# Hybrid block: dilated attention plus gated delta recurrence over 1024 tokens

A Trainium2 kernel in Tile, and a series of changes to it. Each change is traced through the code, then its result is given.

The kernel normalises 1024 tokens and keeps them as fp16 high and low parts in `h_hi` and `h_lo`. Projections run as units of a `Feed`: weights are staged through `wst`, and `feed.tick` places projection steps between the steps of the main work on PE. One branch is rotary attention over three dilations. The other builds per-chunk matrices, solves and merges them, and carries a state `Sb` over 16 chunks of 64 tokens; gates, an output product and a final norm follow. PE keeps program order under `tc.manual_schedule(engines={nc.tensor.engine})`, while the remaining work, apart from a start phase in which `V` and `SC` keep program order too, is ordered by tracked dependencies and by the slots of each tag in SBUF and in the PSUM tags `mm`, `S`, `G` and `O`.

## The inputs

The reference program's inputs, by name, type and shape:

~~~text
x: float32 [1, 1024, 1024]
norm_w: float32 [1, 1024]
w_in: float32 [1, 1024, 9232]
conv_w: float32 [1, 4, 1536]
a_log: float32 [1, 8]
dt_bias: float32 [1, 8]
gdn_norm_w: float32 [1, 64]
w_up_a: float32 [1, 512, 1024]
w_up_b: float32 [1, 512, 1024]
w_out: float32 [1, 1024, 1024]
final_norm_w: float32 [1024]
~~~

## The kernel

This version passes the check below. Parts that the changes do not touch are left out, as marked.

~~~python
from contextlib import ExitStack
import numpy as np
import concourse.bass as bass
import concourse.tile as tile
from concourse import mybir
from concourse._compat import with_exitstack
F32 = mybir.dt.float32
F16 = mybir.dt.float16
BF16 = mybir.dt.bfloat16
AF = mybir.ActivationFunctionType
ALU = mybir.AluOpType
AX = mybir.AxisListType
PSUM = bass.MemoryType.PSUM
S = 1024
D = 1024
KT = 8
EPS = 1e-6
H_SCALE = 16.0
W_SCALE = 256.0
P_SCALE = 1.0 / (H_SCALE * W_SCALE)
NEG = -1.0e30
U_ATT = 0
U_GDN = 18
U_Z = 24
U_GATE = 28
N_UNITS = 36
RUNS = 32
SOLVE_LATER = 1500
FETCH = (8, 14)
ATT_LEAD = 8
ATT_PACE = (2, 2, 1)
ATT_PACE_LAST = (2, 1, 1)
V_LAG = 14
K_LAG = 4
Q_LAG = 10
PACE = (3, 2, 3)
OB_LAG = 12
MERGE_LAG = 1
T0 = 2
M_LAG = 12
def att_unit(g, hs, what):
    return U_ATT + (g * 2 + hs) * 3 + what
def gdn_unit(hb, what):
    return U_GDN + hb * 3 + what
@with_exitstack
def hybrid_block(ctx: ExitStack, tc: tile.TileContext, A, dbg=None):
    nc = tc.nc
    V, SC, PE, GP = nc.vector, nc.scalar, nc.tensor, nc.gpsimd
    def dump(name, ap):
        if dbg and name in dbg:
            nc.sync.dma_start(out=dbg[name], in_=ap)
    def STT(out, in0, scalar, in1, op0, op1, eng=None):
        (eng or V).scalar_tensor_tensor(out, in0, scalar, in1, op0=op0, op1=op1)
    def TT(out, in0, in1, op, eng=None):
        (eng or V).tensor_tensor(out, in0, in1, op)
    ctx.enter_context(tc.manual_schedule(engines={nc.tensor.engine}))
    base = ctx.enter_context(tc.tile_pool(name="base", bufs=1))
    ps = ctx.enter_context(tc.tile_pool(name="ps", bufs=1, space=PSUM))
    def bank(tag, bufs):
        return ps.tile([128, 512], F32, name=f"ps_{tag}", tag=tag, bufs=bufs)
    start = [ctx.enter_context(ExitStack()) for _ in range(2)]
    wst = ctx.enter_context(tc.tile_pool(name="wst", bufs=1))
    sp = start[0].enter_context(tc.tile_pool(name="start", bufs=1))
    spr = start[1].enter_context(tc.tile_pool(name="startr", bufs=1, side="right"))
    xt = sp.tile([128, 4, D], F32, name="xt")
    xs = {i: spr.tile([128, KT, 256], F32, name=f"xs{i}") for i in (2, 3)}
    nwr = spr.tile([128, D], F32, name="nwr")
    def load_xt(t, c):
        cs = slice(512 * c, 512 * c + 512)
        nc.sync.dma_start(out=xt[:, t, cs], in_=A["x"][t * 128:t * 128 + 128, cs])
    def load_x(i):
        for c in range(2):
            nc.sync.dma_start(out=xs[i][:, 4 * c:4 * c + 4], in_=A["xT"][i - 2, :, 4 * c:4 * c + 4])
    for c in range(2):
        load_xt(0, c)
    nc.sync.dma_start(out=nwr, in_=A["nwr"])
    cons = base.tile([128, A["cons"].shape[1]], F32, name="cons")
    nc.sync.dma_start(out=cons[:, :128 + KT], in_=A["cons"][:, :128 + KT])
    off = [0]
    def part(n):
        off[0] += n
        return cons[:, off[0] - n:off[0]]
# ... lines 83 to 94 left out
    hide_b = base.tile([128, 64], BF16, name="hide_b")
    ident_b = base.tile([128, 128], BF16, name="ident_b")
    cw = base.tile([128, 12, 4], F32, name="cw")
    epsc = base.tile([128, 1], F32, name="epsc")
    V.memset(epsc, EPS)
    onec = base.tile([128, 1], F32, name="onec")
    V.memset(onec, 1.0)
    h_hi = base.tile([128, KT, S], F16, name="h_hi", tag="h_hi")
    h_lo = base.tile([128, KT, S], F16, name="h_lo", tag="h_lo")
    nw16 = base.tile([128, KT], F32, name="nw16")
    V.tensor_scalar(nw16, normw, H_SCALE, None, op0=ALU.mult)
    first = base.tile([128, 1], F32, name="first")
    SC.activation(first, epsc, AF.Sqrt)
    def load_w(src, c, n=256, eng=None):
        st = wst.tile([128, 4, n], F32, name="wstage", tag="wstage", bufs=2)
        (eng or nc.gpsimd).dma_start(out=st, in_=src[:, 4 * c:4 * c + 4])
        return st
    def w_hi(st, hi, c):
        SC.activation(hi[:, 4 * c:4 * c + 4], st, AF.Copy, scale=W_SCALE)
    def w_lo(st, hi, lo, c):
        STT(lo[:, 4 * c:4 * c + 4], st, W_SCALE, hi[:, 4 * c:4 * c + 4], ALU.mult, ALU.subtract)
    def unit_tiles():
        return [wst.tile([128, KT, 256], F16, name=n, tag=n, bufs=2) for n in ("whi", "wlo")]
    def mm3_steps(out, w, mov, ks=range(KT), first=True, last=True):
        wh, wl = w
        mh, ml = mov
# ... lines 121 to 127 left out
    def mm3(*a, **kw):
        for _ in mm3_steps(*a, **kw):
            pass
# ... lines 131 to 141 left out
    class Feed:
        def __init__(self):
            self.units, self.done, self.cur, self.late, self.now = [], set(), None, [], 0
            self.w, self.fetched = {}, []
        def add(self, name, src, gen):
            self.units.append((name, src, gen))
        def later(self, n, fn):
            self.late.append((self.now + n, fn))
        def split(self, st, hi, lo, c):
            w_hi(st, hi, c)
            w_lo(st, hi, lo, c)
        def fetch(self, src, tiles, at):
            for c in range(2):
                with tc.high_priority():
                    st = load_w(src, c)
                if at:
                    self.later(at[c], lambda st=st, c=c: self.split(st, *tiles, c))
                else:
                    self.split(st, *tiles, c)
        def prefetch(self, i, at):
            if i < len(self.units) and i not in self.w:
                self.w[i] = unit_tiles()
                self.fetch(self.units[i][1], self.w[i], at)
        def step(self):
# ... lines 166 to 183 left out
            return True
        def tick(self, n, limit=None):
            for _ in range(n):
                if limit in self.done or not self.step():
                    break
        def until(self, name):
            while name not in self.done:
                assert self.step()
        def run(self, main, limit=None):
            for n in main:
                self.tick(n, limit)
    feed = Feed()
    rr = base.tile([128, 8], F32, name="rr")
    diag = base.tile([128, 2, 128], F32, name="diag", tag="diag", bufs=1)
    def add_squares(i, acc, c):
        eng = GP
        for k in (4 * c, 4 * c + 2):
            dst = acc if k == 0 else sp.tile([128, 2, 256], F32, name="sq", tag="sq", bufs=2)
            SC.activation(dst, xs[i][:, k:k + 2], AF.Square)
            if k:
                TT(acc, acc, dst, ALU.add, eng)
        if c:
            TT(acc[:, 0], acc[:, 0], acc[:, 1], ALU.add, eng)
    def new_acc(i):
        return xt[:, i, 0:512].rearrange("p (a b) -> p a b", a=2)
    def rstd(i, acc):
        pr = bank("G", 2)
        for tt in range(2):
            PE.matmul(pr[:, tt:tt + 1], lhsT=acc[:, 0, tt * 128:tt * 128 + 128], rhs=ones[:, 0:1],
                      start=(tt == 0), stop=True, skip_group_check=True)
        r = rr[:, 2 * i:2 * i + 2]
        SC.activation(r, pr[:, 0:2], AF.Sqrt, bias=epsc, scale=1.0 / D)
        V.reciprocal(r, r)
        TT(diag, ident[:, None, :].to_broadcast([128, 2, 128]), r[:, :, None].to_broadcast([128, 2, 128]), ALU.mult)
    def spread(i):
        pb = bank("G", 2)
        PE.matmul(pb[:, :256], lhsT=ones, rhs=diag.rearrange("p a b -> p (a b)"), start=True, stop=True)
        return pb
    def scale_x(i, pb, c, eng=None):
        for k in range(4 * c, 4 * c + 4):
            x = xs[i][:, k]
            STT(x, x, nw16[:, k:k + 1], pb[:, :256], ALU.mult, ALU.mult, eng)
    def split_h(i, c, n=4):
        for k in range(4 * c, 4 * c + 4, n):
            x, hl = xs[i][:, k:k + n], [h[:, k:k + n, i * 256:i * 256 + 256] for h in (h_hi, h_lo)]
            SC.copy(hl[0], x)
            TT(hl[1], x, hl[0], ALU.subtract)
    def quarter(p, w, ct, i):
        cs, ts = slice(ct * 128, ct * 128 + 128), slice(i * 256, i * 256 + 256)
        mm3(p[:, i % 2 * 256:i % 2 * 256 + 256], (lambda k: w[0][:, k, cs], lambda k: w[1][:, k, cs]),
            (lambda k: h_hi[:, k, ts], lambda k: h_lo[:, k, ts]), first=(i % 2 == 0))
    def rstd_rows(t):
        for c in range(2):
            junk = sp.tile([128, 2, 256], F32, name="sq", tag="sq", bufs=2).rearrange("p a b -> p (a b)")
            SC.activation(junk, xt[:, t, 512 * c:512 * c + 512], AF.Square, accum_out=ss[:, 2 * t + c:2 * t + c + 1])
        s0, s1 = ss[:, 2 * t:2 * t + 1], ss[:, 2 * t + 1:2 * t + 2]
        SC.activation(s0, s0, AF.Identity, bias=epsc, scale=1.0 / D)
        SC.activation(s1, s1, AF.Sqrt, bias=s0, scale=1.0 / D)
        V.reciprocal(s1, s1)
    def scale_rows(t):
        for c in range(2):
            x, n = xt[:, t, 512 * c:512 * c + 512], nwr[:, 512 * c:512 * c + 512]
            STT(x, x, ss[:, 2 * t + 1:2 * t + 2], n, ALU.mult, ALU.mult)
    def turn_rows(t):
        pts = [bank("G", 2), bank("G", 2)]
        for k in range(KT):
            PE.transpose(pts[k // 4][:, k % 4 * 128:k % 4 * 128 + 128], xt[:, t, 128 * k:128 * k + 128], ident)
        return pts
    def split_rows(t, pts, cs=(0, 1)):
        for c in cs:
            p = pts[c].rearrange("p (k n) -> p k n", k=4)
            hi, lo = [h[:, 4 * c:4 * c + 4, t * 128:t * 128 + 128] for h in (h_hi, h_lo)]
            SC.activation(hi, p, AF.Copy, scale=H_SCALE)
            STT(lo, p, H_SCALE, hi, ALU.mult, ALU.subtract)
    def rows_product(ps_, w, t, c):
        ts = slice(t * 128, t * 128 + 128)
        for a, b in ((0, h_hi), (0, h_lo), (1, h_hi)):
            for ct in range(2):
                for k in range(4 * c, 4 * c + 4):
                    PE.matmul(ps_[ct][:, ts], lhsT=w[a][:, k, ct * 128:ct * 128 + 128], rhs=b[:, k, ts],
                              start=(a == 0 and b is h_hi and t == 0 and k == 0), stop=(a == 1 and k == KT - 1),
                              skip_group_check=True)
# ... lines 266 to 278 left out
    ss = base.tile([128, 8], F32, name="ss0")
    with tc.manual_schedule(engines={nc.vector.engine, nc.scalar.engine}):
# ... lines 281 to 338 left out
        V.tensor_copy(hide_b, hide64)
        V.tensor_copy(ident_b, ident)
        V.tensor_scalar(cw, convw, 0.5 * P_SCALE, None, op0=ALU.mult)
        q = [bank("mm", 3), bank("O", 1)]
        for ct in range(2):
            quarter(q[ct], wq, ct, 2)
    for e in reversed(start):
        e.close()
    o4 = ctx.enter_context(tc.tile_pool(name="o4", bufs=1))
    oT = {}
    def new_oT(br, ct, pool):
        oT[br, ct] = pool.tile([128, S], F32, name=f"oT{br}{ct}", tag=f"oT{br}", bufs=5)
    dram = {}
    for g in (1, 2):
        for hs in range(2):
            dram[g, hs] = tc.dram_tile([S, 264], F32, name=f"og{g}{hs}")
    kp_ = ctx.enter_context(ExitStack())
    kp = kp_.enter_context(tc.tile_pool(name="keys", bufs=1, side="right"))
    kT = [kp.tile([128, 16, 64], F32, name=f"kT{c}") for c in range(4)]
    att = ctx.enter_context(ExitStack())
    ap = att.enter_context(tc.tile_pool(name="att", bufs=1, side="right"))
    ropex = ctx.enter_context(ExitStack())
    ropex.enter_context(tc.tile_pool(name="gap", bufs=1)).tile([128, 512], F32, name="gap")
    rp = ropex.enter_context(tc.tile_pool(name="rope", bufs=1))
    tabs = rp.tile([128, 2, S], F32, name="tabs")
    nc.sync.dma_start(out=tabs, in_=A["tabs"])
    amask = ap.tile([128, 384], F32, name="amask")
    nc.sync.dma_start(out=amask, in_=A["amask"])
    DIL = (1, 4, 8)
    def rope_evict(p, ct, offset=None):
        with tc.high_priority(offset=offset):
            x = rp.tile([128, 512], F32, name="rx", tag=f"rx{ct}", bufs=2)
            SC.copy(x, p)
        return x
    def rope_half(g, pt, hf, ab, offset=0):
        d = DIL[g]
        ts = slice(hf * 512, hf * 512 + 512)
        with tc.high_priority(offset=offset):
            cos, sin = tabs[:, 0, ts], tabs[:, 1, ts]
            for n, (u, v, op) in (("A", (0, 1, ALU.subtract)), ("B", (1, 0, ALU.add))):
                t1 = rp.tile([128, 512], F32, name="rt1", tag="rt1", bufs=1)
                t2 = rp.tile([128, 512], F32, name="rt2", tag="rt2", bufs=1)
                TT(t1, ab[u], cos, ALU.mult)
                TT(t2, ab[v], sin, ALU.mult)
                o = rp.tile([128, 512], F32, name="ro", tag="ro", bufs=2)
                TT(o, t1, t2, op)
                ov = o.rearrange("p (n r) -> p r n", r=d)
                nn = 512 // d
                dst = [pt[n + x].rearrange("p (r n) -> p r n", r=d)[:, :, hf * nn:hf * nn + nn]
                       for x in "hl"]
                SC.copy(dst[0], ov)
                TT(dst[1], ov, dst[0], ALU.subtract)
    def rope_out(pt, pieces):
        with tc.high_priority():
            for name, dst in pieces:
                for hd in range(4):
                    for o in dst(hd):
                        nc.sync.dma_start(out=o, in_=pt[name][32 * hd:32 * hd + 32])
    def rope_tiles():
        return {n: rp.tile([128, S], F16, name=f"pc{n}", tag=f"pc{n}", bufs=1) for n in ("Ah", "Al", "Bh", "Bl")}
# ... lines 399 to 404 left out
                def out(p):
                    ab.append(rope_evict(p, len(ab)))
                    if len(ab) == 2:
                        rope_half(g, pt, hf, ab)
                        if hf == 1:
                            rope_out(pt, pieces)
# ... lines 411 to 413 left out
    def rope_first(g, ws, pieces):
        pts = [rope_tiles(), {}]
        for n in "AB":
            both = ap.tile([128, 2, S], F16, name=f"pk{n}", tag="Vh" if n == "A" else "Vl", bufs=2)
# ... lines 418 to 428 left out
    def qk_tiles():
        return (ap.tile([128, 4, S], F16, name="Qs", tag="Qs", bufs=2),
                ap.tile([128, 4, S], F16, name="Ks", tag="Ks", bufs=2),
                ap.tile([128, 2, S], F16, name="Kl", tag="Kl", bufs=2))
    def pieces_of(tiles, what):
        Q, K, Kl = tiles[:3]
        def qrow(base_even, base_odd):
            return lambda hd: [Q[b:b + 32, hd] for b in [base_even if hd % 2 == 0 else base_odd]]
# ... lines 437 to 444 left out
    def tok(g, h, k, j):
        if g == 0:
            return h[:, k, j * 128:j * 128 + 128]
        if g == 1:
            return h[:, k].rearrange("p (n r) -> p r n", r=4)[:, j // 2, 128 * (j % 2):128 * (j % 2) + 128]
        return h[:, k].rearrange("p (n r) -> p r n", r=8)[:, j]
    def v_unit(g, tiles):
        def gen(w):
            wh, wl = w
            Vh = ap.tile([128, 8, 256], F16, name="Vh", tag="Vh", bufs=2)
            Vl = ap.tile([128, 8, 256], F16, name="Vl", tag="Vl", bufs=2)
# ... lines 456 to 473 left out
    def att_run(g, hs, ts, pace):
# ... lines 475 to 477 left out
        def blocks(j):
            if g == 2:
                return [j]
            first = j == 0 if g == 0 else j % 2 == 0
            return [j] if first else [j - 1, j]
        def scores(s):
# ... lines 484 to 487 left out
            if par == 0:
                osbs[j] = ap.tile([128, 264], F32, name="osb", tag="osb", bufs=3)
# ... lines 490 to 501 left out
            P = ap.tile([128, 2, 256], F32, name="sm", tag="sm", bufs=2)
# ... lines 503 to 512 left out
        def turn(s):
            nk = len(blocks(steps[s][0]))
            P = Ps.pop(s)
            pt = bank("G", 2)
            for u in range(2):
                for i in range(nk):
                    c = (u * nk + i) * 128
                    PE.transpose(pt[:, c:c + 128], P[:, u, i * 128:i * 128 + 128], ident)
            n = 256 * nk
            th = ap.tile([128, 512], F16, name="th", tag="th", bufs=2)
            tl = ap.tile([128, 512], F16, name="tl", tag="tl", bufs=2)
            with tc.high_priority():
                SC.copy(th[:, :n], pt[:, :n])
                TT(tl[:, :n], pt[:, :n], th[:, :n], ALU.subtract)
            ths[s] = th, tl
# ... lines 528 to 573 left out
    def combine(hs, j, osb):
        rows = slice(j * 128, j * 128 + 128)
        og = ap.tile([128, 2, 264], F32, name="og", tag="og", bufs=2)
        for i, g in enumerate((1, 2)):
            nc.sync.dma_start(out=og[:, i], in_=dram[g, hs][rows])
        md = ap.tile([128, 3, 8], F32, name="md", tag="md", bufs=2)
        V.tensor_copy(md[:, 0], osb[:, 256:264])
        V.tensor_copy(md[:, 1:3], og[:, :, 256:264])
        sml = ap.tile([128, 3, 4], F32, name="sml", tag="sml", bufs=2)
        f = ap.tile([128, 3, 4], F32, name="f", tag="f", bufs=2)
        mx = ap.tile([128, 3, 4], F32, name="mx", tag="mx", bufs=2)
# ... lines 585 to 593 left out
        def hv(x):
            return x.rearrange("p (h v) -> p h v", v=64)
        for i, src in ((1, og[:, 0, :256]), (2, og[:, 1, :256]), (0, osb[:, :256])):
            TT(hv(src), hv(src), f[:, i, :, None].to_broadcast([128, 4, 64]), ALU.mult)
        acc = ap.tile([128, 256], F32, name="acc", tag="acc", bufs=2)
        TT(acc, og[:, 0, :256], og[:, 1, :256], ALU.add)
        TT(acc, acc, osb[:, :256], ALU.add)
        def turn_out():
            pt = bank("G", 2)
            for c in range(2):
                PE.transpose(pt[:, c * 128:c * 128 + 128], acc[:, c * 128:c * 128 + 128], ident)
            for c in range(2):
                SC.copy(oT["a", 2 * hs + c][:, rows], pt[:, c * 128:c * 128 + 128])
        return turn_out
    wba = wst.tile([128, 4, 256], F32, name="wba", tag="wstage", bufs=2)[:, 0, :128].rearrange("p (k c) -> p k c", c=16)
    nc.gpsimd.dma_start(out=wba, in_=A["w_ba"])
    wbas = base.tile([128, KT, 32], F16, name="wbas", tag="diag", bufs=1)
# ... lines 611 to 615 left out
    def gate_unit(i, out):
        br, u = ("a", i) if i < 4 else ("b", i - 4)
        def gen(w):
            for c in range(2):
                for hf in range(2):
                    def take(p):
                        with tc.high_priority():
                            out(br, 2 * u + c, hf, p)
                    yield from proj(w, c, hf, take)
        feed.add(("gate", i), A["w"][U_GATE + i], gen)
    def gate_spill(br, dt, hf, p):
        if hf == 0:
            gsp[br, dt] = tc.dram_tile([128, S], F32, name=f"gsp{br}{dt}")
        t = gpool[0].tile([128, 512], F32, name="gst", tag=gpool[1], bufs=2)
        SC.activation(t, p, AF.Tanh, scale=0.5 * P_SCALE)
        nc.sync.dma_start(out=gsp[br, dt][:, hf * 512:hf * 512 + 512], in_=t)
    def gate_keep(pool, tag, bufs):
        def f(br, dt, hf, p):
            if hf == 0:
                sig[br, dt] = pool().tile([128, S], F32, name=f"sg{br}{dt}", tag=tag, bufs=bufs)
            SC.activation(sig[br, dt][:, hf * 512:hf * 512 + 512], p, AF.Tanh, scale=0.5 * P_SCALE)
        return f
    sets = [(g, hs) for g in (2, 1, 0) for hs in range(2)]
    tiles = {}
    def tiles_of(s):
        def get():
            if s not in tiles:
                tiles[s] = list(qk_tiles())
            return tiles[s]
        return get
# ... lines 646 to 667 left out
    pp_ = pctx.enter_context(tc.tile_pool(name="gpre", bufs=1))
    gpool[:] = pp_, "gst"
    def conv_unit(hb, what, dst_of, then=None):
        def gen(w):
            for c in range(2):
                cidx = 4 * what + 2 * hb + c
                dst = dst_of(c)
                last = []
                for hf in range(2):
                    def take(p):
                        with tc.high_priority():
                            xc = pp_.tile([128, 515], F32, name="xc", tag="xc", bufs=2)
                            if hf == 0:
                                V.memset(xc[:, 0:3], 0.0)
                            else:
                                V.tensor_copy(xc[:, 0:3], last[0][:, 512:515])
                            SC.copy(xc[:, 3:515], p)
                            a = pp_.tile([128, 512], F32, name="ca", tag="ca", bufs=2)
                            SC.activation(a, p, AF.Copy, scale=cw[:, cidx, 3:4])
                            for j in (2, 1, 0):
                                STT(a, xc[:, j:j + 512], cw[:, cidx, j:j + 1], a, ALU.mult, ALU.add)
                            th = pp_.tile([128, 512], F32, name="cth", tag="cth", bufs=1)
                            SC.activation(th, a, AF.Tanh)
                            STT(dst[:, 8 * hf:8 * hf + 8].rearrange("p c i -> p (c i)"), th, 1.0, a,
                                ALU.add, ALU.mult)
                        last.append(xc)
                        if hf == 1 and then:
                            then(c, dst)
                    yield from proj(w, c, hf, take)
        feed.add(("gdn", hb, what), A["w"][gdn_unit(hb, what)], gen)
# ... lines 698 to 701 left out
    ba = pp_.tile([128, 8, 16], F32, name="ba")
# ... lines 703 to 714 left out
    beta = kp.tile([128, 8, 8], F32, name="beta")
    gg = kp.tile([128, 8, 8], F32, name="gg")
    tmpa = pp_.tile([128, 8, 8], F32, name="tmpa")
# ... lines 718 to 720 left out
    TT(gg, ba[:, :, 8:16], dtb[:, None, :].to_broadcast([128, 8, 8]), ALU.add)
    STT(tmpa, gg, -1.0, gg, ALU.mult, ALU.max)
    SC.activation(tmpa, tmpa, AF.Exp, scale=-1.0)
    SC.activation(tmpa, tmpa, AF.Ln, bias=onec)
    STT(gg, gg, 0.0, tmpa, ALU.max, ALU.add)
    ea = pp_.tile([128, 8], F32, name="ea")
    SC.activation(ea, alog, AF.Exp)
    STT(gg, gg, -1.0, ea[:, None, :].to_broadcast([128, 8, 8]), ALU.mult, ALU.mult)
    eG = kp.tile([128, 8, 8], F32, name="eG")
    eGl = kp.tile([128, 8, 8], F32, name="eGl")
    dec = kp.tile([128, 8, 2, 4], F32, name="dec")
    feed.tick(5)
    pg = bank("G", 2)
    ggf = gg.rearrange("p t h -> p (t h)")
    PE.matmul(pg[:, 0:64], lhsT=upto, rhs=ggf, start=True, stop=True, skip_group_check=True)
    PE.matmul(pg[:, 64:128], lhsT=later, rhs=ggf, start=False, stop=True, skip_group_check=True)
    gx = pp_.tile([128, 8, 2, 8], F32, name="gx")
    for c2 in range(2):
        V.tensor_scalar(gx[:, :, c2], gg, half_ind[:, c2:c2 + 1], None, op0=ALU.mult)
    ones64 = pp_.tile([128, 64], F32, name="ones64")
    V.memset(ones64, 1.0)
    for h2 in range(2):
        PE.matmul(pg[64 * h2:64 * h2 + 64, 128:192], lhsT=ones64,
                  rhs=gx.rearrange("p t c (q e) -> p (t c) q e", e=2)[:, :, :, h2],
                  start=False, stop=True, skip_group_check=True)
    SC.activation(eG.rearrange("p t h -> p (t h)"), pg[:, 0:64], AF.Exp)
    SC.activation(eGl.rearrange("p t h -> p (t h)"), pg[:, 64:128], AF.Exp)
    SC.activation(dec.rearrange("p t c q -> p (t c q)"), pg[:, 128:192], AF.Exp)
    for n, t_ in (("beta", beta), ("gg", gg), ("eG", eG), ("eGl", eGl), ("dec", dec)):
        dump(n, t_)
    feed.tick(ATT_LEAD)
    feed.run(att_run(*sets[-1], tiles[sets[-1]], ATT_PACE_LAST))
    for ct in range(4):
        dump(f"oTa{ct}", oT["a", ct])
    att.close()
    gctx = ctx.enter_context(ExitStack())
    gp = gctx.enter_context(tc.tile_pool(name="gdn", bufs=1, side="right"))
    p2_ = pctx.enter_context(tc.tile_pool(name="gpre2", bufs=1))
    def bc(x, n):
        return x[..., None].to_broadcast(list(x.shape) + [n])
    qT = [gp.tile([128, 16, 64], F32, name=f"qT{c}") for c in range(4)]
    E = [gp.tile([128, 8, 2, 2, 64], F32, name=f"E{hb}") for hb in range(2)]
    MT = [gp.tile([128, 8, 2, 2, 64], F32, name=f"MT{hb}") for hb in range(2)]
    Sb = gp.tile([128, 4, 64], F32, name="Sb")
    GP.memset(Sb, 0.0)
    Rv = gp.tile([128, 8, 8, 64], F32, name="Rv")
    kss = gp.tile([128, 8, 4], F32, name="kss")
    rk = gp.tile([128, 8, 8], F32, name="rk")
    rq = gp.tile([128, 8, 8], F32, name="rq")
    brk = gp.tile([128, 8, 8], F32, name="brk")
    bgk = gp.tile([128, 8, 8], F32, name="bgk")
    def rnorm(dst, ssum, post):
        SC.activation(ssum, ssum, AF.Sqrt, bias=epsc)
        V.reciprocal(dst, ssum)
        if post != 1.0:
            V.tensor_scalar(dst, dst, post, None, op0=ALU.mult)
    def heads_h2(x):
        return x.rearrange("p t (q e) -> p t e q", e=2)
    def decay(hb):
        gh = heads_h2(gg[:, :, 4 * hb:4 * hb + 4])
        for t in range(8):
            gm = p2_.tile([128, 2, 2, 64], F32, name="gm", tag="gm", bufs=2)
            TT(gm, bc(gh[:, t], 64), upto64[:, None, None, :].to_broadcast([128, 2, 2, 64]), ALU.mult)
            if t == 0:
                feed.tick(2)
            p = bank("G", 2)
            PE.matmul(p[:, :256], lhsT=later, rhs=gm.rearrange("p a b c -> p (a b c)"), start=True, stop=False)
            PE.matmul(p[:, :256], lhsT=ident_b, rhs=hide_b[:, None, :].to_broadcast([128, 4, 64]),
                      start=False, stop=True)
            SC.activation(E[hb][:, t].rearrange("p a b c -> p (a b c)"), p[:, :256], AF.Exp)
            feed.tick(2)
    def sumsq(hb, src, dst):
        for t0 in range(0, 8, 2):
            p = bank("S", 2)
            for t in (0, 1):
                for c in range(2):
                    o = (2 * t + c) * 128
                    PE.transpose(p[:, o:o + 128],
                                 src[2 * hb + c][:, 2 * (t0 + t):2 * (t0 + t) + 2].rearrange("p c i -> p (c i)"), ident)
            SC.activation(p, p, AF.Square)
            V.tensor_reduce(dst[:, t0:t0 + 2], p.rearrange("p (t h c) -> p t h c", t=2, c=64), AX.X, ALU.add)
            feed.tick(2)
    def pairs(hb, src, dst):
        for t0 in (0, 4):
            for h2 in range(2):
                p = bank("G", 2)
                rows = slice(64 * h2, 64 * h2 + 64)
                for tt in range(4):
                    for c in range(2):
                        for c2 in range(2):
                            ch = 2 * (t0 + tt) + c2
                            o = (tt * 2 + c) * 64
                            PE.matmul(p[64 * c2:64 * c2 + 64, o:o + 64], lhsT=kT[2 * hb + c][rows, ch],
                                      rhs=src[2 * hb + c][rows, ch], start=(tt == 0 and c == 0), stop=True,
                                      skip_group_check=True)
                fl = lambda x: x[:, t0:t0 + 4, h2].rearrange("p t q i -> p t (q i)")
                TT(fl(dst), p.rearrange("p (t m) -> p t m", t=4), fl(E[hb]), ALU.mult)
                feed.tick(2)
    def keys_side(hb):
        hsl = slice(4 * hb, 4 * hb + 4)
        sumsq(hb, kT, kss)
        rnorm(rk[:, :, hsl], kss, 1.0)
        TT(brk[:, :, hsl], rk[:, :, hsl], beta[:, :, hsl], ALU.mult)
        TT(bgk[:, :, hsl], brk[:, :, hsl], eG[:, :, hsl], ALU.mult)
        pack = p2_.tile([128, 2, 8, 4], F32, name="pack", tag="pack", bufs=1)
        for i, x in enumerate((brk, rk)):
            V.tensor_copy(pack[:, i].rearrange("p t (e q) -> p t e q", e=2), heads_h2(x[:, :, hsl]))
        pairs(hb, kT, MT[hb])
        m_d = tc.dram_tile([4, 32, 32, 32], F32, name=f"m_d{hb}")
        for kb in range(4):
            b = kb % 2
            nc.sync.dma_start(out=m_d[kb].rearrange("n j i -> j n i"),
                              in_=MT[hb][32 * kb:32 * kb + 32].rearrange("p t e q i -> p (t e q) i")[:, :, 32 * b:32 * b + 32])
        feed.tick(4)
        pp = bank("G", 2)
        PE.transpose(pp[0:64, 0:128], pack.rearrange("p a t h -> p (a t h)"), ident)
        packT = p2_.tile([64, 128], F32, name="packT", tag="packT", bufs=1)
        SC.copy(packT, pp[0:64, 0:128])
        sc_d = tc.dram_tile([2, 4, 32, 32], F32, name=f"sc_d{hb}")
        for i in range(2):
            nc.sync.dma_start(out=sc_d[i].rearrange("k n i -> n k i"),
                              in_=packT[32 * i:32 * i + 32].rearrange("p (k i) -> p k i", i=32))
        bsc = p2_.tile([128, 2, 32], F32, name="bsc", tag="bsc", bufs=2)
        nc.sync.dma_start(out=bsc, in_=sc_d.rearrange("a k n i -> (k n) a i"))
        return m_d, bsc
    def solve(hb, m_d, bsc):
        As = p2_.tile([128, 32, 32], F32, name="As", tag="As", bufs=1)
# ... lines 848 to 850 left out
        X = p2_.tile([128, 32, 32], F32, name="X", tag="X", bufs=1)
        GP.memset(X, 0.0)
        GP.memset(X.rearrange("p a b -> p (a b)")[:, ::33], 1.0)
        for k in range(31):
            n = 31 - k
            tmp = p2_.tile([128, 256], F32, name="stmp", tag="stmp", bufs=1)
# ... lines 857 to 860 left out
        T1 = p2_.tile([128, 32, 32], F32, name="T1", tag="As", bufs=1)
# ... lines 862 to 868 left out
    def merge(hb, u_d, t_d):
        U = MT[hb]
        T1p = p2_.tile([128, 8, 4, 32], F32, name="T1p", tag="T1p", bufs=1)
# ... lines 872 to 878 left out
        def left(t):
            py = bank("S", 2)
            for h in range(4):
                for c2 in range(2):
                    r = 64 * c2
                    PE.matmul(py[r + 32:r + 64, h * 32:h * 32 + 32],
                              lhsT=U[r:r + 32, t, h // 2, h % 2, 32:64], rhs=T1p[r:r + 32, t, h],
                              start=(h == 0), stop=True, skip_group_check=True)
            Y = p2_.tile([128, 4, 32], F32, name="Y", tag="Y", bufs=MERGE_LAG + 1)
            bh = brk[:, t, 4 * hb:4 * hb + 4].rearrange("p (q e) -> p e q", e=2)
            for c2 in range(2):
                r = slice(64 * c2 + 32, 64 * c2 + 64)
                with tc.high_priority():
                    TT(Y[r].rearrange("p (e q) i -> p e q i", e=2),
                   py[r, :128].rearrange("p (e q i) -> p e q i", e=2, q=2), bc(bh[r], 32), ALU.mult)
            return Y
        def right(t, Y):
            pu = bank("O", 1)
            for h in range(4):
                for c2 in range(2):
                    r = 64 * c2
                    PE.matmul(pu[r:r + 32, h * 32:h * 32 + 32], lhsT=Y[r + 32:r + 64, h],
                              rhs=U[r + 32:r + 64, t, h // 2, h % 2, 32:64],
                              start=(h == 0), stop=True, skip_group_check=True)
            for c2 in range(2):
                r = slice(64 * c2, 64 * c2 + 32)
                with tc.high_priority():
                    SC.copy(U[r, t, :, :, 32:64], pu[r, :128].rearrange("p (e q i) -> p e q i", e=2, q=2))
        Ys = {}
        for t in range(8 + MERGE_LAG):
            if t < 8:
                Ys[t] = left(t)
            feed.tick({0: T0, 8: 2}.get(t, 1))
            if t >= MERGE_LAG:
                right(t - MERGE_LAG, Ys.pop(t - MERGE_LAG))
                feed.tick(1)
    def values(hb):
        def then(c, vT):
            h0 = 4 * hb + 2 * c
            def turn(t0):
                p = bank("O", 1)
                for tt in range(4):
                    PE.transpose(p[:, tt * 128:tt * 128 + 128],
                                 vT[:, 2 * (t0 + tt):2 * (t0 + tt) + 2].rearrange("p c i -> p (c i)"), ident)
                TT(Rv[:, t0:t0 + 4, h0:h0 + 2], p.rearrange("p (t h v) -> p t h v", t=4, v=64),
                   bc(beta[:, t0:t0 + 4, h0:h0 + 2], 64), ALU.mult)
            feed.later(V_LAG, lambda: turn(0))
            feed.later(V_LAG + 3, lambda: turn(4))
        conv_unit(hb, 2, lambda c: p2_.tile([128, 16, 64], F32, name="vT", tag="vT", bufs=2), then)
# ... lines 928 to 930 left out
    for hb in range(2):
        conv_unit(hb, 0, lambda c, hb=hb: qT[2 * hb + c])
    gate_unit(5, gate_spill)
    side, solved = [], []
    for hb in range(2):
        decay(hb)
    for hb in range(2):
        feed.until(("gdn", hb, 1))
        feed.tick(K_LAG)
        side.append(keys_side(hb))
        with tc.high_priority(offset=-SOLVE_LATER):
            solved.append(solve(hb, *side[hb]))
    feed.until(("gdn", 1, 2))
    feed.tick(M_LAG)
    merge(0, *solved[0])
    for hb in range(2):
        feed.until(("gdn", hb, 0))
        if hb:
            merge(1, *solved[1])
        else:
            feed.tick(Q_LAG)
        pairs(hb, qT, E[hb])
# ... lines 953 to 958 left out
    cp = cctx.enter_context(tc.tile_pool(name="chain", bufs=1, side="right"))
    fp = ctx.enter_context(tc.tile_pool(name="fin", bufs=1))
    fpb = ctx.enter_context(tc.tile_pool(name="finb", bufs=1))
    osp = {}
    zs = {}
    def z_unit(br, u, take):
        def gen(w):
            for c in range(2):
                for hf in range(2):
                    def out(p):
                        take(br, 2 * u + c, hf, p)
                    yield from proj(w, c, hf, out)
        feed.add(("z", br, u), A["w"][U_Z + 2 * (br == "b") + u], gen)
    def z_silu(out, p):
        with tc.high_priority():
            th = fp.tile([128, 512], F32, name="zt", tag="zt", bufs=1)
            SC.activation(th, p, AF.Tanh, scale=0.5 * P_SCALE)
            STT(out, th, 1.0, p, ALU.add, ALU.mult)
    def z_now(br, ct, hf, p):
        ts = slice(hf * 512, hf * 512 + 512)
        gate = fp.tile([128, 512], F32, name="zs", tag="zs", bufs=2)
        z_silu(gate, p)
        STT(gate, gate, 0.5 * P_SCALE * H_SCALE, oT[br, ct][:, ts], ALU.mult, ALU.mult)
        if hf == 0:
            osp[br, ct] = o4.tile([128, 2, S], F16, name=f"os{br}{ct}", tag=f"oT{br}", bufs=5)
        n = osp[br, ct]
        SC.copy(n[:, 0, ts], gate)
        TT(n[:, 1, ts], gate, n[:, 0, ts], ALU.subtract)
    def z_keep(br, ct, hf, p):
        if hf == 0:
            zs[ct] = fpb.tile([128, S], F32, name=f"zb{ct}", tag="oTb", bufs=5)
        z_silu(zs[ct][:, hf * 512:hf * 512 + 512], p)
# ... lines 991 to 996 left out
    oss = gp.tile([128, 8, 8], F32, name="oss")
    ob = Rv
    def pv(x):
        return x.rearrange("p (h v) -> p h v", v=64)
    for t in range(8):
        if t == 1:
            rnorm(rq, rq, 0.125)
        pkt = bank("G", 2)
        for c in range(4):
            PE.transpose(pkt[:, c * 128:c * 128 + 128],
                         kT[c][:, 2 * t:2 * t + 2].rearrange("p c i -> p (c i)"), ident)
        kdec = cp.tile([128, 8, 64], F32, name="kdec", tag="kdec", bufs=1)
        with tc.high_priority():
            TT(kdec, pv(pkt), bc(eGl[:, t], 64), ALU.mult)
        oq = cp.tile([128, 8, 64], F32, name="oq", tag="oq", bufs=1)
        vn = cp.tile([128, 8, 64], F32, name="vn", tag="vn", bufs=2)
        for c2 in range(2):
            ch = 2 * t + c2
            r = slice(64 * c2, 64 * c2 + 64)
            z = Rv[:, 0]
            if ch:
                z = cp.tile([128, 8, 64], F32, name="z", tag="z", bufs=1)
                pkq = [bank("S", 2), bank("S", 2)]
                for i, src in enumerate((kT, qT)):
                    for h2, p in enumerate(pkq):
                        e = slice(64 * h2, 64 * h2 + 64)
                        for c in range(4):
                            o = (4 * i + c) * 64
                            PE.matmul(p[r, o:o + 64], lhsT=src[c][e, ch], rhs=Sb[e, c], start=(i == 0 and c == 0),
                                      stop=True, skip_group_check=True)
                with tc.high_priority():
                    for h2, p in enumerate(pkq):
                        TT(z[r, h2::2], pv(p[r])[:, :4], bc(bgk[r, t, h2::2], 64), ALU.mult)
                    TT(z[r], Rv[r, t], z[r], ALU.subtract)
                for h2, p in enumerate(pkq):
                    TT(oq[r, h2::2], pv(p[r])[:, 4:], bc(eG[r, t, h2::2], 64), ALU.mult)
                TT(Sb, Sb, bc(dec[:, t, c2], 64), ALU.mult)
            else:
                GP.memset(oq[r], 0.0)
            feed.tick(PACE[0])
            pvn = bank("O", 1)
            for h in range(8):
                PE.matmul(pvn[r, h * 64:h * 64 + 64], lhsT=U[h // 4][r, t, h % 2, (h % 4) // 2], rhs=z[r, h],
                          start=(h == 0), stop=True, skip_group_check=True)
            with tc.high_priority():
                TT(vn[r], pv(pvn[r]), bc(rk[r, t], 64), ALU.mult)
            feed.tick(PACE[1])
            pS = bank("G", 2)
            for h in range(8):
                e = slice(64 * (h % 2), 64 * (h % 2) + 64)
                PE.matmul(pS[e, h // 2 * 64:h // 2 * 64 + 64], lhsT=kdec[r, h], rhs=vn[r, h],
                          start=(h < 2), stop=True, skip_group_check=True)
            with tc.high_priority():
                TT(Sb, Sb, pS[:, :256].rearrange("p (c v) -> p c v", v=64), ALU.add)
            feed.tick(PACE[2])
        po = bank("G", 2)
        for c2 in range(2):
            r = slice(64 * c2, 64 * c2 + 64)
            for h in range(8):
                PE.matmul(po[r, h * 64:h * 64 + 64], lhsT=at[h // 4][r, t, h % 2, (h % 4) // 2], rhs=vn[r, h],
                          start=(h == 0), stop=True, skip_group_check=True)
        TT(ob[:, t], oq, pv(po), ALU.add)
        sq = cp.tile([128, 8, 64], F32, name="gsq2", tag="gsq2", bufs=1)
        SC.activation(sq, ob[:, t], AF.Square)
        V.tensor_reduce(oss[:, t], sq, AX.X, ALU.add)
    fac = gp.tile([128, 8, 8], F32, name="fac")
    TT(fac, rq, rq, ALU.mult)
    STT(fac, fac, 1.0 / 64.0, oss, ALU.mult, ALU.mult)
    SC.activation(fac, fac, AF.Sqrt, bias=epsc)
    V.reciprocal(fac, fac)
    TT(fac, fac, rq, ALU.mult)
    for t in range(8):
        TT(ob[:, t], ob[:, t], bc(fac[:, t], 64), ALU.mult)
    feed.tick(OB_LAG)
    for hf in range(2):
        for ct in range(4):
            ts = slice(hf * 512, hf * 512 + 512)
            p = bank("G", 2)
            for t in range(4):
                PE.transpose(p[:, t * 128:t * 128 + 128],
                             ob[:, 4 * hf + t, 2 * ct:2 * ct + 2].rearrange("p h v -> p (h v)"), ident)
            STT(zs[ct][:, ts], p, gnw, zs[ct][:, ts], ALU.mult, ALU.mult)
            n = osp["b", ct] if ("b", ct) in osp else fpb.tile([128, 2, S], F16, name=f"osb{ct}", tag="oTb", bufs=5)
# ... lines 1080 to 1082 left out
            STT(n[:, 1, ts], zs[ct][:, ts], sc, n[:, 0, ts], ALU.mult, ALU.subtract)
            feed.tick(2)
    feed.until(("gate", 6))
    cctx.close()
    gctx.close()
    kp_.close()
    fp2 = ctx.enter_context(tc.tile_pool(name="fin2", bufs=1))
    NR = 10
    gate_unit(7, gate_keep(lambda: fp2, "sgk", 2))
    for br, dt in sorted(gsp, key=lambda x: x[::-1]):
        sig[br, dt] = fp2.tile([128, S], F32, name=f"sg{br}{dt}", tag="sg2", bufs=NR)
        nc.sync.dma_start(out=sig[br, dt], in_=gsp[br, dt])
    m_hi = base.tile([128, KT, S], F16, name="m_hi", tag="h_hi")
    m_lo = base.tile([128, KT, S], F16, name="m_lo", tag="h_lo")
    wo_hi = fp2.tile([128, KT, D], F16, name="wo_hi")
    wo_lo = fp2.tile([128, KT, D], F16, name="wo_lo")
# ... lines 1099 to 1129 left out
    fw = fp2.tile([128, D], F32, name="fw")
    nc.sync.dma_start(out=fw, in_=A["fnw"])
    for t in range(8):
        tk = slice(t * 128, t * 128 + 128)
        xr = fp2.tile([128, D], F32, name="xr", tag="sg2", bufs=NR)
        nc.sync.dma_start(out=xr, in_=A["x"][tk])
        ss = fp2.tile([128, 4], F32, name="ss", tag="ss", bufs=2)
        junk = fp2.tile([128, 512], F32, name="junk", tag="sg2", bufs=NR)
        y = fp2.tile([128, D], F32, name="y", tag="sg2", bufs=NR) if t == 7 else xr
# ... lines 1139 to 1161 left out
def _constants():
# ... lines 1163 to 1178 left out
    tabs = np.stack([np.tile(np.cos(ang).T, (4, 1)), np.tile(np.sin(ang).T, (4, 1))], axis=1) * sc
# ... lines 1180 to 1204 left out
def _layout(x, norm_w, w_in, conv_w, a_log, dt_bias, gdn_norm_w, w_up_a, w_up_b, w_out, final_norm_w):
# ... lines 1206 to 1209 left out
    cons = np.concatenate([
# ... lines 1211 to 1216 left out
        np.tile(np.asarray(gdn_norm_w)[0], 2).reshape(128, 1),
# ... lines 1218 to 1235 left out
def kernel(**inputs):
# ... lines 1237 to 1240 left out
    aps = {n: nc.dram_tensor(f"in_{n}", a.shape, mybir.dt.from_np(a.dtype), kind="ExternalInput").ap()
           for n, a in arrays.items()}
    aps["out"] = nc.dram_tensor("out_0", (S, D), F32, kind="ExternalOutput").ap()
# ... lines 1244 to 1248 left out
~~~

## The check

Each version is built for the chip and then run in the instruction-level simulator with its race detector on. The run must end, and the outputs must be finite and agree with the reference within bounds. A version can fail by a data race (a PSUM bank conflict among them), a semaphore race, a deadlock, NaN or inf, wrong values, a read of memory that it has not written, or a refusal by the build. The simulator fills memory that was never written with NaN and refuses most reads of bytes that still belong to an earlier tile. Tile gives a tile its slot at its first write; tiles of one tag take their slots in the order in which the code first writes them, while other ready work may be reordered; a deadlock over slots is found when the kernel is built.

## Change 1, to the kernel above

~~~diff
--- before.py
+++ after.py
@@ -761,7 +761,7 @@
     qT = [gp.tile([128, 16, 64], F32, name=f"qT{c}") for c in range(4)]
     E = [gp.tile([128, 8, 2, 2, 64], F32, name=f"E{hb}") for hb in range(2)]
     MT = [gp.tile([128, 8, 2, 2, 64], F32, name=f"MT{hb}") for hb in range(2)]
-    Sb = gp.tile([128, 4, 64], F32, name="Sb")
+    Sb = gp.tile([128, 4, 128], F32, name="Sb")
     GP.memset(Sb, 0.0)
     Rv = gp.tile([128, 8, 8, 64], F32, name="Rv")
     kss = gp.tile([128, 8, 4], F32, name="kss")
@@ -789,7 +789,16 @@
                       start=False, stop=True)
             SC.activation(E[hb][:, t].rearrange("p a b c -> p (a b c)"), p[:, :256], AF.Exp)
             feed.tick(2)
-    def sumsq(hb, src, dst):
+    kd_d = tc.dram_tile([8, 128, 8, 64], F32, name="kd_d")
+    kds = []
+    def spill_keys(hb, t0, p):
+        hs = slice(4 * hb, 4 * hb + 4)
+        if t0 % 4 == 0:
+            kds[:] = [p2_.tile([128, 8, 4, 32], F32, name="kd", tag="T1p", bufs=1)]
+        kd = kds[0].rearrange("p a b c -> p (a b c)").rearrange("p (t h c) -> p t h c", t=4, c=64)[:, t0 % 4:t0 % 4 + 2]
+        TT(kd, p.rearrange("p (t h c) -> p t h c", t=2, c=64), bc(eGl[:, t0:t0 + 2, hs], 64), ALU.mult)
+        nc.sync.dma_start(out=kd_d[t0:t0 + 2, :, hs].rearrange("t p h c -> p t h c"), in_=kd)
+    def sumsq(hb, src, dst, take=None):
         for t0 in range(0, 8, 2):
             p = bank("S", 2)
             for t in (0, 1):
@@ -797,6 +806,8 @@
                     o = (2 * t + c) * 128
                     PE.transpose(p[:, o:o + 128],
                                  src[2 * hb + c][:, 2 * (t0 + t):2 * (t0 + t) + 2].rearrange("p c i -> p (c i)"), ident)
+            if take:
+                take(hb, t0, p)
             SC.activation(p, p, AF.Square)
             V.tensor_reduce(dst[:, t0:t0 + 2], p.rearrange("p (t h c) -> p t h c", t=2, c=64), AX.X, ALU.add)
             feed.tick(2)
@@ -818,7 +829,7 @@
                 feed.tick(2)
     def keys_side(hb):
         hsl = slice(4 * hb, 4 * hb + 4)
-        sumsq(hb, kT, kss)
+        sumsq(hb, kT, kss, spill_keys)
         rnorm(rk[:, :, hsl], kss, 1.0)
         TT(brk[:, :, hsl], rk[:, :, hsl], beta[:, :, hsl], ALU.mult)
         TT(bgk[:, :, hsl], brk[:, :, hsl], eG[:, :, hsl], ALU.mult)
@@ -1001,13 +1012,8 @@
     for t in range(8):
         if t == 1:
             rnorm(rq, rq, 0.125)
-        pkt = bank("G", 2)
-        for c in range(4):
-            PE.transpose(pkt[:, c * 128:c * 128 + 128],
-                         kT[c][:, 2 * t:2 * t + 2].rearrange("p c i -> p (c i)"), ident)
-        kdec = cp.tile([128, 8, 64], F32, name="kdec", tag="kdec", bufs=1)
-        with tc.high_priority():
-            TT(kdec, pv(pkt), bc(eGl[:, t], 64), ALU.mult)
+        kdec = cp.tile([128, 8, 64], F32, name="kdec", tag="kdec", bufs=2)
+        nc.sync.dma_start(out=kdec, in_=kd_d[t])
         oq = cp.tile([128, 8, 64], F32, name="oq", tag="oq", bufs=1)
         vn = cp.tile([128, 8, 64], F32, name="vn", tag="vn", bufs=2)
         for c2 in range(2):
@@ -1016,21 +1022,16 @@
             z = Rv[:, 0]
             if ch:
                 z = cp.tile([128, 8, 64], F32, name="z", tag="z", bufs=1)
-                pkq = [bank("S", 2), bank("S", 2)]
-                for i, src in enumerate((kT, qT)):
-                    for h2, p in enumerate(pkq):
-                        e = slice(64 * h2, 64 * h2 + 64)
-                        for c in range(4):
-                            o = (4 * i + c) * 64
-                            PE.matmul(p[r, o:o + 64], lhsT=src[c][e, ch], rhs=Sb[e, c], start=(i == 0 and c == 0),
-                                      stop=True, skip_group_check=True)
+                pk, pq = [bank("S", 2), bank("S", 2)]
+                for p, src in ((pk, kT), (pq, qT)):
+                    for c in range(4):
+                        PE.matmul(p[r, c * 128:c * 128 + 128], lhsT=src[c][:, ch], rhs=Sb[:, c],
+                                  start=(c == 0), stop=True, skip_group_check=True)
                 with tc.high_priority():
-                    for h2, p in enumerate(pkq):
-                        TT(z[r, h2::2], pv(p[r])[:, :4], bc(bgk[r, t, h2::2], 64), ALU.mult)
+                    TT(z[r], pv(pk[r]), bc(bgk[r, t], 64), ALU.mult)
                     TT(z[r], Rv[r, t], z[r], ALU.subtract)
-                for h2, p in enumerate(pkq):
-                    TT(oq[r, h2::2], pv(p[r])[:, 4:], bc(eG[r, t, h2::2], 64), ALU.mult)
-                TT(Sb, Sb, bc(dec[:, t, c2], 64), ALU.mult)
+                TT(oq[r], pv(pq[r]), bc(eG[r, t], 64), ALU.mult)
+                TT(Sb, Sb, bc(dec[:, t, c2], 128), ALU.mult)
             else:
                 GP.memset(oq[r], 0.0)
             feed.tick(PACE[0])
@@ -1047,7 +1048,9 @@
                 PE.matmul(pS[e, h // 2 * 64:h // 2 * 64 + 64], lhsT=kdec[r, h], rhs=vn[r, h],
                           start=(h < 2), stop=True, skip_group_check=True)
             with tc.high_priority():
-                TT(Sb, Sb, pS[:, :256].rearrange("p (c v) -> p c v", v=64), ALU.add)
+                for h2 in range(2):
+                    e = slice(64 * h2, 64 * h2 + 64)
+                    TT(Sb[e, :, e], Sb[e, :, e], pS[e, :256].rearrange("p (c v) -> p c v", v=64), ALU.add)
             feed.tick(PACE[2])
         po = bank("G", 2)
         for c2 in range(2):
@@ -1056,9 +1059,8 @@
                 PE.matmul(po[r, h * 64:h * 64 + 64], lhsT=at[h // 4][r, t, h % 2, (h % 4) // 2], rhs=vn[r, h],
                           start=(h == 0), stop=True, skip_group_check=True)
         TT(ob[:, t], oq, pv(po), ALU.add)
-        sq = cp.tile([128, 8, 64], F32, name="gsq2", tag="gsq2", bufs=1)
-        SC.activation(sq, ob[:, t], AF.Square)
-        V.tensor_reduce(oss[:, t], sq, AX.X, ALU.add)
+        SC.activation(oq, ob[:, t], AF.Square)
+        V.tensor_reduce(oss[:, t], oq, AX.X, ALU.add)
     fac = gp.tile([128, 8, 8], F32, name="fac")
     TT(fac, rq, rq, ALU.mult)
     STT(fac, fac, 1.0 / 64.0, oss, ALU.mult, ALU.mult)
~~~

The change scales the transposed keys in `sumsq`, spills them to `kd_d` for `kdec` to reload, and widens `Sb` so that one matmul covers two heads. Two things are to be checked: whether the blocks of `Sb` outside `Sb[e, :, e]` are zero at every matmul, and whether `kd` and `T1p` can share one slot with every spill finished before the slot's next first write.

`GP.memset(Sb, 0.0)` clears all 4 x 128 columns. Two printed lines write `Sb` afterwards. The product with `bc(dec[:, t, c2], 128)` leaves a zero at zero, and the add touches only `Sb[e, :, e]`: partitions 0-63 with columns 0-63, and 64-127 with 64-127. The other blocks are therefore zero at every matmul, and head `2c + h2` lands at column `c * 128 + 64 * h2`, the order of `bgk[r, t]` and `eG[r, t]`. The four products fill 512 columns of one bank. `start=(c == 0)` clears the written bits once, and by the Trainium skill's page "PSUM — Partial Sum Buffer" the other three then overwrite.

A `kd` tile has 8 x 4 x 32 = 1024 elements, viewed as 4 x 4 x 64, and two calls fill its halves. The two `keys_side` calls make four such tiles, all before `merge(0, *solved[0])` makes the first `T1p`. Each is freed by its spill DMAs, which need only `TT` results from `p` and `eGl`. No later PE instruction stands in that chain, so every spill finishes before the slot passes on.

Verdict: it passes the check.

Result: the version passed the check.

## Change 2, on top of change 1

~~~diff
--- before.py
+++ after.py
@@ -23,7 +23,6 @@
 U_GDN = 18
 U_Z = 24
 U_GATE = 28
-N_UNITS = 36
 RUNS = 32
 SOLVE_LATER = 1500
 FETCH = (8, 14)
@@ -358,7 +357,6 @@
     att = ctx.enter_context(ExitStack())
     ap = att.enter_context(tc.tile_pool(name="att", bufs=1, side="right"))
     ropex = ctx.enter_context(ExitStack())
-    ropex.enter_context(tc.tile_pool(name="gap", bufs=1)).tile([128, 512], F32, name="gap")
     rp = ropex.enter_context(tc.tile_pool(name="rope", bufs=1))
     tabs = rp.tile([128, 2, S], F32, name="tabs")
     nc.sync.dma_start(out=tabs, in_=A["tabs"])
@@ -746,12 +744,8 @@
     SC.activation(eG.rearrange("p t h -> p (t h)"), pg[:, 0:64], AF.Exp)
     SC.activation(eGl.rearrange("p t h -> p (t h)"), pg[:, 64:128], AF.Exp)
     SC.activation(dec.rearrange("p t c q -> p (t c q)"), pg[:, 128:192], AF.Exp)
-    for n, t_ in (("beta", beta), ("gg", gg), ("eG", eG), ("eGl", eGl), ("dec", dec)):
-        dump(n, t_)
     feed.tick(ATT_LEAD)
     feed.run(att_run(*sets[-1], tiles[sets[-1]], ATT_PACE_LAST))
-    for ct in range(4):
-        dump(f"oTa{ct}", oT["a", ct])
     att.close()
     gctx = ctx.enter_context(ExitStack())
     gp = gctx.enter_context(tc.tile_pool(name="gdn", bufs=1, side="right"))
@@ -796,7 +790,8 @@
         if t0 % 4 == 0:
             kds[:] = [p2_.tile([128, 8, 4, 32], F32, name="kd", tag="T1p", bufs=1)]
         kd = kds[0].rearrange("p a b c -> p (a b c)").rearrange("p (t h c) -> p t h c", t=4, c=64)[:, t0 % 4:t0 % 4 + 2]
-        TT(kd, p.rearrange("p (t h c) -> p t h c", t=2, c=64), bc(eGl[:, t0:t0 + 2, hs], 64), ALU.mult)
+        with tc.high_priority():
+            TT(kd, p.rearrange("p (t h c) -> p t h c", t=2, c=64), bc(eGl[:, t0:t0 + 2, hs], 64), ALU.mult)
         nc.sync.dma_start(out=kd_d[t0:t0 + 2, :, hs].rearrange("t p h c -> p t h c"), in_=kd)
     def sumsq(hb, src, dst, take=None):
         for t0 in range(0, 8, 2):
@@ -808,8 +803,9 @@
                                  src[2 * hb + c][:, 2 * (t0 + t):2 * (t0 + t) + 2].rearrange("p c i -> p (c i)"), ident)
             if take:
                 take(hb, t0, p)
-            SC.activation(p, p, AF.Square)
-            V.tensor_reduce(dst[:, t0:t0 + 2], p.rearrange("p (t h c) -> p t h c", t=2, c=64), AX.X, ALU.add)
+            with tc.high_priority():
+                SC.activation(p, p, AF.Square)
+                V.tensor_reduce(dst[:, t0:t0 + 2], p.rearrange("p (t h c) -> p t h c", t=2, c=64), AX.X, ALU.add)
             feed.tick(2)
     def pairs(hb, src, dst):
         for t0 in (0, 4):
@@ -825,7 +821,8 @@
                                       rhs=src[2 * hb + c][rows, ch], start=(tt == 0 and c == 0), stop=True,
                                       skip_group_check=True)
                 fl = lambda x: x[:, t0:t0 + 4, h2].rearrange("p t q i -> p t (q i)")
-                TT(fl(dst), p.rearrange("p (t m) -> p t m", t=4), fl(E[hb]), ALU.mult)
+                with tc.high_priority():
+                    TT(fl(dst), p.rearrange("p (t m) -> p t m", t=4), fl(E[hb]), ALU.mult)
                 feed.tick(2)
     def keys_side(hb):
         hsl = slice(4 * hb, 4 * hb + 4)
@@ -919,7 +916,7 @@
         for t in range(8 + MERGE_LAG):
             if t < 8:
                 Ys[t] = left(t)
-            feed.tick({0: T0, 8: 2}.get(t, 1))
+            feed.tick(2 if t in (0, 8) else 1)
             if t >= MERGE_LAG:
                 right(t - MERGE_LAG, Ys.pop(t - MERGE_LAG))
                 feed.tick(1)
@@ -931,8 +928,9 @@
                 for tt in range(4):
                     PE.transpose(p[:, tt * 128:tt * 128 + 128],
                                  vT[:, 2 * (t0 + tt):2 * (t0 + tt) + 2].rearrange("p c i -> p (c i)"), ident)
-                TT(Rv[:, t0:t0 + 4, h0:h0 + 2], p.rearrange("p (t h v) -> p t h v", t=4, v=64),
-                   bc(beta[:, t0:t0 + 4, h0:h0 + 2], 64), ALU.mult)
+                with tc.high_priority():
+                    TT(Rv[:, t0:t0 + 4, h0:h0 + 2], p.rearrange("p (t h v) -> p t h v", t=4, v=64),
+                       bc(beta[:, t0:t0 + 4, h0:h0 + 2], 64), ALU.mult)
             feed.later(V_LAG, lambda: turn(0))
             feed.later(V_LAG + 3, lambda: turn(4))
         conv_unit(hb, 2, lambda c: p2_.tile([128, 16, 64], F32, name="vT", tag="vT", bufs=2), then)
~~~

The change removes `N_UNITS`, the `gap` pool and the `dump` loops, inlines the tick counts in `merge`, and raises the priority of several PSUM readers. Two things are to be checked: whether the raised reads in `spill_keys`, `sumsq`, `pairs` and `turn` keep their data and slot order without a deadlock, and whether the pools from `rope` onward are placed soundly without `gap`.

`tc.high_priority()` changes which ready instruction goes first; it removes no dependency. In `sumsq` the `TT` into `kd` reads `p`, `SC.activation(p, p, AF.Square)` overwrites `p`, and the reduce reads it, so these three stay in that order. The raised `TT` in `pairs` needs `p` and `E[hb]`, and the one in `turn` needs `p` and `beta`, all written earlier.

The banks concerned have 2 slots for `S`, 2 for `G` and 1 for `O`. Each is freed by these readers, whose PE producers stand ahead of them. The single `T1p` slot passes through four `kd` tiles; the unraised spill DMA needs only its `TT`, so it frees the slot. None of these waits points to a later PE instruction. With `T0 = 2`, `{0: T0, 8: 2}.get(t, 1)` and `2 if t in (0, 8) else 1` give equal ticks.

The `gap` tile was 2048 bytes, never written or read, in a pool that left with `ropex`. Without it `rope` can move by 2048 bytes, but its tiles are still reached by handle and written before they are read, and `start` is closed before it opens.

Verdict: it passes the check.

Result: the version passed the check.

## Change 3, on top of change 2

~~~diff
--- before.py
+++ after.py
@@ -32,22 +32,18 @@
 V_LAG = 14
 K_LAG = 4
 Q_LAG = 10
-PACE = (3, 2, 3)
+PACE = (4, 2, 2)
 OB_LAG = 12
 MERGE_LAG = 1
-T0 = 2
 M_LAG = 12
 def att_unit(g, hs, what):
     return U_ATT + (g * 2 + hs) * 3 + what
 def gdn_unit(hb, what):
     return U_GDN + hb * 3 + what
 @with_exitstack
-def hybrid_block(ctx: ExitStack, tc: tile.TileContext, A, dbg=None):
+def hybrid_block(ctx: ExitStack, tc: tile.TileContext, A):
     nc = tc.nc
     V, SC, PE, GP = nc.vector, nc.scalar, nc.tensor, nc.gpsimd
-    def dump(name, ap):
-        if dbg and name in dbg:
-            nc.sync.dma_start(out=dbg[name], in_=ap)
     def STT(out, in0, scalar, in1, op0, op1, eng=None):
         (eng or V).scalar_tensor_tensor(out, in0, scalar, in1, op0=op0, op1=op1)
     def TT(out, in0, in1, op, eng=None):
~~~

The change moves one feed tick per chain step from after the `Sb` update to before `pvn`, and removes `T0`, `dump` and the `dbg` parameter. Two things are to be checked: whether the feed units' tiles and PSUM banks still get slots in the new PE order, and whether no remaining line or caller uses `T0`, `dump` or `dbg`.

`PACE` goes from 3 + 2 + 3 to 4 + 2 + 2, so each of the 16 chain steps still runs 8 ticks and leaves the feed at the same unit position. One tick per step moves ahead of the `pvn` matmuls. The printed takes `z_now`, `z_keep` and `gate_spill` read their own `p` and `oT` or scratch tiles; none reads `Sb`, `z`, `vn` or `kdec`. Their tags (`zt`, `zs`, `gst`, `oTb` and the `oT{br}` of `z_now`) are not the chain's (`kdec`, `oq`, `z`, `vn`), so the first-write order inside each tag stays.

In the chain, the `S` banks are freed by the `TT` into `z` and `oq`, `pvn` by the one into `vn`, `pS` by the one into `Sb`, and `po` by the one into `ob`. Each of those reads PE results that stand earlier, so no bank of the chain waits on a later PE instruction.

The version it starts from already has the number 2 in place of `T0` in `merge`, and neither of the two `dump` loops. In the printed lines `dbg` was read only inside `dump` and had a default, and the printed part of `kernel` builds inputs and `aps["out"]` only. All three names are free to go.

Verdict: it passes the check.

Result: the version passed the check.

## Change 4, on top of change 2

~~~diff
--- before.py
+++ after.py
@@ -32,22 +32,18 @@
 V_LAG = 14
 K_LAG = 4
 Q_LAG = 10
-PACE = (3, 2, 3)
+PACE = (4, 2, 2)
 OB_LAG = 12
 MERGE_LAG = 1
-T0 = 2
 M_LAG = 12
 def att_unit(g, hs, what):
     return U_ATT + (g * 2 + hs) * 3 + what
 def gdn_unit(hb, what):
     return U_GDN + hb * 3 + what
 @with_exitstack
-def hybrid_block(ctx: ExitStack, tc: tile.TileContext, A, dbg=None):
+def hybrid_block(ctx: ExitStack, tc: tile.TileContext, A):
     nc = tc.nc
     V, SC, PE, GP = nc.vector, nc.scalar, nc.tensor, nc.gpsimd
-    def dump(name, ap):
-        if dbg and name in dbg:
-            nc.sync.dma_start(out=dbg[name], in_=ap)
     def STT(out, in0, scalar, in1, op0, op1, eng=None):
         (eng or V).scalar_tensor_tensor(out, in0, scalar, in1, op0=op0, op1=op1)
     def TT(out, in0, in1, op, eng=None):
@@ -801,11 +797,8 @@
                     o = (2 * t + c) * 128
                     PE.transpose(p[:, o:o + 128],
                                  src[2 * hb + c][:, 2 * (t0 + t):2 * (t0 + t) + 2].rearrange("p c i -> p (c i)"), ident)
-            if take:
-                take(hb, t0, p)
-            with tc.high_priority():
-                SC.activation(p, p, AF.Square)
-                V.tensor_reduce(dst[:, t0:t0 + 2], p.rearrange("p (t h c) -> p t h c", t=2, c=64), AX.X, ALU.add)
+            SC.activation(p, p, AF.Square)
+            V.tensor_reduce(dst[:, t0:t0 + 2], p.rearrange("p (t h c) -> p t h c", t=2, c=64), AX.X, ALU.add)
             feed.tick(2)
     def pairs(hb, src, dst):
         for t0 in (0, 4):
~~~

The change sets `PACE` to `(4, 2, 2)`, removes `T0`, `dump` and `dbg`, and takes the `take` call and the priority block out of `sumsq`. Two things are to be checked: whether the feed's tiles and banks still get slots under the new `PACE`, and whether every part of `kd_d` is written before the DMA into `kdec` reads it.

`PACE` changes from 3 + 2 + 3 to 4 + 2 + 2, 8 ticks per chain step in both. The printed takes read their own `p`, `oT` and scratch tiles and share no tag with `kdec`, `oq`, `z` or `vn`, and the chain's banks are freed by `TT` lines that read earlier PE results. The moved tick blocks no slot. `T0` and `dump` have no printed reader left.

`kd_d` has one writer, the `nc.sync.dma_start(out=kd_d[t0:t0 + 2, :, hs]...` inside `spill_keys`. `keys_side` still passes that function in `sumsq(hb, kT, kss, spill_keys)`, but `sumsq` called it only through `take(hb, t0, p)`, under `if take:`. With those two lines gone the argument is accepted and never used. None of the 8 x 128 x 8 x 64 elements of `kd_d` is written.

The chain still issues `nc.sync.dma_start(out=kdec, in_=kd_d[t])`. With no earlier writer the DMA has no write of `kd_d` to wait for, and at `t = 0` it reads memory that the simulator filled with NaN. On a chip it would fetch stale bytes as keys, so `pS` and `Sb` would be wrong there too.

Verdict: it produces NaN or inf.

Result: the version produced NaN or inf.

~~~text
NonfiniteError: kd_d_7985 has 65536 nan elements, 100%
~~~
